# Adaptive-norm transformer block with feed-forward and two further attention mixers

A Trainium2 kernel in Tile, and a series of changes to it. Each change is traced through the code, then its result is given.

`Stream` brings weight blocks in through four `raw` tiles on the sync queue, splits each block whose `kind` is `None` into a rounded high part (ScalarE) and a low remainder (VectorE), and hands the pairs to TensorE, where `mm3` adds three products for a slice of a block. While `st.extra` is set, pairs alternate between its slices and the `hi`/`lo` tags, and `ready` counts the pairs split but not yet taken. The first norm's shift and scale are computed in five steps: `ada0` items in the same stream accumulate on VectorE, put their last block through TensorE into a row, and `step_mod` sums both and writes feature tiles of `XH` and `XL`. `st.limit` keeps the stream from running `ada0` more than one step ahead of `step_mod`. Tracked dependences between instructions and the slots of each tag order the engines; partial sums of the first projection rest in `part`.

## The inputs

The reference program's inputs, by name, type and shape:

~~~text
x: float32 [1, 256, 2048]
c: float32 [1, 2048]
w_ada: float32 [1, 2048, 12288]
b_ada: float32 [1, 12288]
norm1_w: float32 [1, 2048]
w_in: float32 [1, 2048, 8192]
q_norm_w: float32 [1, 128]
k_norm_w: float32 [1, 128]
w_pool: float32 [1, 4, 256, 256]
pool_scale: float32 [1, 1024]
w_a_up: float32 [1, 1024, 2048]
w_b_up: float32 [1, 1024, 2048]
w_o: float32 [1, 2048, 2048]
norm2_w: float32 [1, 2048]
w_ff1: float32 [1, 2048, 8192]
w_ff2: float32 [1, 8192, 2048]
positions_2: int32 [1, 256]
norm_w_2: float32 [2, 2048]
final_norm_w_2: float32 [2048]
a_w_in_2: float32 [1, 2048, 4608]
a_sinks_2: float32 [1, 32]
a_w_out_2: float32 [1, 2048, 2048]
b_w_in_2: float32 [1, 2048, 5728]
b_cmp_k_pos_2: float32 [1, 32, 64]
b_cmp_k_w1_2: float32 [1, 2048, 256]
b_cmp_k_w2_2: float32 [1, 256, 64]
b_cmp_v_pos_2: float32 [1, 32, 64]
b_cmp_v_w1_2: float32 [1, 2048, 256]
b_cmp_v_w2_2: float32 [1, 256, 64]
b_w_out_2: float32 [1, 2048, 2048]
c_w_in_2: float32 [0, 2048, 8192]
c_conv_w_2: float32 [0, 3, 2048]
c_w_out_2: float32 [0, 2048, 2048]
~~~

## The kernel

This version passes the check below. Parts that the changes do not touch are left out, as marked.

~~~python
import math
from contextlib import ExitStack
import numpy as np
import concourse.bass as bass
import concourse.tile as tile
from concourse import mybir
from concourse._compat import with_exitstack
F32 = mybir.dt.float32
F32R = mybir.dt.float32r
I32 = mybir.dt.int32
AF = mybir.ActivationFunctionType
OP = mybir.AluOpType
AX = mybir.AxisListType
S = 256
D = 2048
KT = 16
BIG = 1.0e30
SET_EXP_TANH = 0
SET_LN_EXP = 6
SET_SIN = 9
STEPS = ((0, 2), (2, 2), (4, 4), (8, 4), (12, 4))
class Stream:
    RAW, PARTS, AHEAD = 4, 4, 3
    def __init__(self, nc, pool, items):
        self.nc, self.pool, self.items = nc, pool, items
        self.loaded = self.split = self.used = self.ready = 0
        self.parts = {}
        self.raws = {}
        self.extra = None
        self.pairs = 0
        self.limit = 0
    def _pair(self):
        self.pairs += 1
        if self.extra and self.pairs % 2:
            i = (self.pairs // 2) % (len(self.extra) // 2)
            return self.extra[2 * i:2 * i + 2]
        return self._tile("hi", F32R, self.PARTS), self._tile("lo", F32R, self.PARTS)
    def _tile(self, tag, dt, bufs):
        return self.pool.tile([128, 1024], dt, tag=tag, name=tag, bufs=bufs)
    def _load(self):
        while self.loaded < len(self.items) and self.loaded - self.split < self.RAW:
            key, ap, (a, b), kind = self.items[self.loaded]
            t = self._tile("raw", F32, self.RAW)
            self.nc.sync.dma_start(t[:, : a * b].rearrange("p (a b) -> p a b", a=a), ap)
            self.raws[self.loaded] = t
            self.loaded += 1
    def fill(self):
        self._load()
        while self.split < self.loaded:
            key, ap, (a, b), kind = self.items[self.split]
            if key[0] == "ada0" and key[2] > self.limit:
                break
            if kind is None and self.ready >= (self.AHEAD + (len(self.extra) // 2 if self.extra else 0)):
                break
            t = self.raws.pop(self.split)
            n = a * b
            if kind is None:
                h, l = self._pair()
                self.nc.scalar.activation(h[:, :n], t[:, :n], AF.Copy)
                self.nc.vector.tensor_sub(l[:, :n], t[:, :n], h[:, :n].bitcast(F32))
                self.parts[self.split] = [v[:, :n].rearrange("p (a b) -> p a b", a=a) for v in (h, l)]
                self.ready += 1
            else:
                kind(key, t[:, :n].rearrange("p (a b) -> p a b", a=a))
            self.split += 1
            self._load()
    def next(self, key):
        self.fill()
        while self.items[self.used][3] is not None:
            self.used += 1
        i = self.used
        assert self.items[i][0] == key, (self.items[i][0], key)
        self.used += 1
        self.ready -= 1
        return self.parts.pop(i)
@with_exitstack
def block_kernel(ctx, tc, x, c, w_ada, b_ada, norm1_w, w_in, q_norm_w, k_norm_w, w_pool, pool_scale, w_a_up,
# ... lines 78 to 80 left out
    con = ctx.enter_context(tc.tile_pool(name="con", bufs=1))
    strm = ctx.enter_context(tc.tile_pool(name="strm", bufs=1))
    bigp = ctx.enter_context(tc.tile_pool(name="bigp", bufs=8))
    wk = ctx.enter_context(tc.tile_pool(name="wk", bufs=1))
    ps = ctx.enter_context(tc.tile_pool(name="ps", bufs=1, space=bass.MemoryType.PSUM))
    dram = ctx.enter_context(tc.tile_pool(name="dram", bufs=1, space=bass.MemoryType.DRAM))
    def b16(name, dt=F32R):
        return bigp.tile([128, 4096], dt, tag="b16", name=name)
    def w2(name, dt=F32, n=512):
        t = wk.tile([128, 512], dt, tag="w2", name=name, bufs=8)
        return t[:, :n]
    def small(name, n, dt=F32):
        t = wk.tile([128, 64], dt, tag="s1", name=name, bufs=8)
        return t[:, :n]
    def const(name, n, dt=F32):
        return con.tile([128, n], dt, name=name)
    def mmb(name="mm"):
        return ps.tile([128, 512], F32, tag="mm", name=name, bufs=2)
    def trb(name="tr"):
        return ps.tile([128, 512], F32, tag="tr", name=name, bufs=2)
    def pvb(name="pv"):
        return ps.tile([128, 512], F32, tag="pv", name=name, bufs=1)
    sc3 = ps.tile([128, 3, 512], F32, tag="sc", name="sc3", bufs=1)
    def act_set(i):
        nc.scalar.add_instruction(mybir.InstLoadActFuncSet(
            name=nc.get_next_instruction_name(), act_func_set_id=i, engine=mybir.EngineType.Activation,
            ins=[], outs=[]))
    act = nc.scalar.activation
    dve = nc.vector
    def mm(o, l, r, start=False, stop=False):
        nc.tensor.matmul(o, l, r, start=start, stop=stop, skip_group_check=True)
    def mm3(o, lh, ll, rh, rl, start=False, stop=False):
        mm(o, lh, rh, start=start)
        mm(o, lh, rl)
        mm(o, ll, rh, stop=stop)
    def f(ap):
        return ap.bitcast(F32)
    def split(h, l, src):
        act(h, src, AF.Copy)
        dve.tensor_sub(l, src, f(h))
    def show(name, ap):
        if dbg is not None:
            dbg(nc, name, ap)
    items = []
    def wblock(key, w, r0, nk, c0, nc_, kind=None):
        items.append((key, w[r0 * 128:(r0 + nk) * 128, c0:c0 + nc_].rearrange("(k p) n -> p k n", p=128),
                      (nk, nc_), kind))
    def wgroup(key, w, c0, width, nk=KT, r0=0):
        kb = 1024 // width
        k = 0
        while k < nk:
            m = min(kb, nk - k)
            wblock(key, w, r0 + k, m, c0, width)
            k += m
    wada, win = w_ada[0], w_in[0]
    acc4 = con.tile([128, 1024], F32, name="acc4")
    cc = {}
    ada_late = []
    def ada0(key, t):
        _, vec, stp, q, last = key
        k0, nk = STEPS[stp]
        w = nk * 128
        if q == 0:
            home = acc4 if stp % 2 == 0 else cc["part0"][:, 3072:4096]
            cc["acc0", stp, vec] = home[:, vec * 512:vec * 512 + w]
        if last:
            row = trb("arow")
        for i in range(1024 // w):
            k = q * (1024 // w) + i
            col = cc["c"][:, k:k + 1]
            if last:
                nc.tensor.matmul(row[0:1, :w], col, t[:, i, :], start=(i == 0), stop=(k == 15))
                continue
            acc = cc["acc0", stp, vec]
            if k == 0:
                dve.tensor_scalar(acc, t[:, i, :], col, None, op0=OP.mult)
            else:
                dve.scalar_tensor_tensor(acc, t[:, i, :], col, acc, op0=OP.mult, op1=OP.add)
        if last:
            r = cc["row0", stp, vec] = w2("arow_s", n=w)
            act(r[0:1], row[0:1, :w], AF.Copy)
    def ada1(key, t):
        _, vec, grp, q = key
        acc = acc4[:, (grp % 2) * 512:(grp % 2 + 1) * 512]
        for i in range(2):
            k = q * 2 + i
            col = cc["c"][:, k:k + 1]
            if k == 0:
                dve.tensor_scalar(acc, t[:, i, :], col, None, op0=OP.mult)
            else:
                dve.scalar_tensor_tensor(acc, t[:, i, :], col, acc, op0=OP.mult, op1=OP.add)
        if q == 7:
            ada_row(vec, grp, acc)
    for vec in (2, 4, 3, 5):
        for grp in range(4):
            for q in range(8):
                c0 = vec * D + grp * 512
                ada_late.append((("ada", vec, grp, q),
                                 wada[q * 256:(q + 1) * 256, c0:c0 + 512].rearrange("(k p) n -> p k n", p=128),
                                 (2, 512), ada1))
    def set_blocks(name, cols, pair):
        for g in range(3):
            wblock((name, pair, g), win, pair * 2, 2, cols[g], 512)
    SET1, SET2 = (1024, 1536, 2048), (2560, 0, 512)
    for stp, (k0, nk) in enumerate(STEPS):
        kb = 1024 // (nk * 128)
        for q in range(16 // kb):
            for vec in (0, 1):
                last = q >= 16 // kb - 1
                wblock(("ada0", vec, stp, q, last), wada, q * kb, kb, vec * D + k0 * 128, nk * 128, ada0)
        for pair in range(k0 // 2, (k0 + nk) // 2):
            set_blocks("s1", SET1, pair)
        if k0 + nk == 8:
            for pair in range(4):
                set_blocks("s2", SET2, pair)
    for pair in range(4, 8):
        set_blocks("s2", SET2, pair)
    main = []
    lead = len(items)
    for g in range(4):
        wgroup(("v", g), win, 3072 + 256 * g, 256)
    for g in range(2):
        items.append((("wp", g), w_pool[0, 2 * g:2 * g + 2].rearrange("g (k p) e -> p (g k) e", p=128), (4, 256), None))
    for g in range(8):
        wgroup(("aup", g), w_a_up[0], 256 * g, 256, nk=8)
    for g in range(8):
        wgroup(("ga", g), win, 4096 + 256 * g, 256)
    for g in range(8):
        wgroup(("gb", g), win, 6144 + 256 * g, 256)
        wgroup(("bup", g), w_b_up[0], 256 * g, 256, nk=8)
    for g in range(8):
        wgroup(("wo", g), w_o[0], 256 * g, 256)
    mark = len(items)
    def ff1_items(ch):
        for g in range(8):
            wgroup(("ff1", ch, g), w_ff1[0], ch * 2048 + 256 * g, 256)
    def ff2_items(ch):
        for g in range(8):
            wgroup(("ff2", ch, g), w_ff2[0], 256 * g, 256, r0=ch * 16)
    ff1_items(0)
    for ch in range(4):
        if ch < 3:
            ff1_items(ch + 1)
        ff2_items(ch)
    ffend = len(items)
    awi, bwi = a_w_in[0], b_w_in[0]
    wgroup(("Ak",), awi, 2048, 256)
# ... lines 228 to 248 left out
    for g in range(8):
        wgroup(("Bo", g), b_w_out[0], 256 * g, 256)
    def weave(seq, extra, ratio):
        res, owed, e = [], 0.0, 0
        for it in seq:
            res.append(it)
            owed += ratio
            while owed >= 1.0 and e < len(extra):
                res.append(extra[e])
                e += 1
                owed -= 1.0
        return res, extra[e:]
    part1, rest = weave(items[lead:mark - 8], ada_late[:96], 0.73)
    assert not rest, len(rest)
    part2, rest = weave(items[mark:ffend], ada_late[96:], 0.8)
    assert not rest
    items[lead:ffend] = part1 + items[mark - 8:mark] + part2
    st = Stream(nc, strm, items)
    ident = const("ident", 128)
    identr = const("identr", 128, F32R)
# ... lines 269 to 275 left out
    def rows(ap, n):
        return ap.rearrange("o (k p) -> (o k) p", p=128)
# ... lines 278 to 291 left out
    nsink = const("nsink", 32)
    nc.scalar.dma_start(nsink, bass.AP(tensor=a_sinks.tensor, offset=a_sinks.offset, ap=[[0, 128], [1, 32]]))
    gp = nc.gpsimd
    gp.memset(onesf, 1.0)
    gp.memset(ident, 0.0)
    gp.affine_select(out=ident, in_=ident, compare_op=OP.not_equal, fill=1.0, base=0, pattern=[[-1, 128]],
                     channel_multiplier=1)
    for i, v in enumerate((1e-6, 1e-5, 1.0, 0.0)):
# ... lines 300 to 304 left out
    gp.memset(ctmp, -1.0)
    gp.affine_select(out=ctmp, in_=ctmp, compare_op=OP.is_ge, fill=0.0, base=0, pattern=[[-1, 128]],
                     channel_multiplier=1)
    dve.tensor_copy(negtri, ctmp)
    sbk = b16("sbk", F32)
    sbmask = sbk[:, 0:512]
    gp.memset(sbmask, 1.0)
    for i in range(2):
        gp.affine_select(out=sbmask[:, i * 256:(i + 1) * 256], in_=sbmask[:, i * 256:(i + 1) * 256],
                         compare_op=OP.is_gt, fill=0.0, base=-128 * i, pattern=[[1, 256]], channel_multiplier=-1)
    sbneg = wk.tile([128, 512], F32R, tag="sqa", name="sbneg", bufs=1)
    dve.tensor_scalar(sbneg, sbmask, BIG, -BIG, op0=OP.mult, op1=OP.add)
    cau = const("cau", 256)
    gp.memset(cau, 0.0)
    gp.affine_select(out=cau[:, 128:256], in_=cau[:, 128:256], compare_op=OP.is_ge, fill=BIG, base=0,
                     pattern=[[-1, 128]], channel_multiplier=1)
    band = const("band", 256)
    gp.memset(band, 0.0)
    gp.affine_select(out=band[:, 0:128], in_=band[:, 0:128], compare_op=OP.is_gt, fill=BIG, base=0,
                     pattern=[[1, 128]], channel_multiplier=-1)
    gp.affine_select(out=band[:, 128:256], in_=band[:, 128:256], compare_op=OP.is_ge, fill=BIG, base=0,
                     pattern=[[-1, 128]], channel_multiplier=1)
    cmpm = const("cmpm", 32)
    gp.memset(cmpm, 0.0)
    for t in range(2):
        m = cmpm[:, t * 16:(t + 1) * 16]
        gp.affine_select(out=m, in_=m, compare_op=OP.is_ge, fill=BIG, base=128 * t - 31, pattern=[[-16, 16]],
                         channel_multiplier=1)
        gp.memset(m[:, 15:16], BIG)
# ... lines 334 to 351 left out
    c3 = float(np.float32(round((2 * math.pi - 6.28125) * 2 ** 17) / 2 ** 17))
    for part in (6.0, 0.28125, c3, 2 * math.pi - 6.28125 - c3):
        dve.scalar_tensor_tensor(ang, turns, -part, ang, op0=OP.mult, op1=OP.add)
    dve.tensor_scalar(ang, ang, 3.1415925, -3.1415925, op0=OP.min, op1=OP.max)
    act_set(SET_SIN)
# ... lines 357 to 363 left out
    colb = const("colb", 90)
    tp = trb()
    nc.tensor.transpose(tp[:, 0:128], rows_a, ident)
    act(cola, tp[:, 0:128], AF.Copy)
    nc.tensor.transpose(tp[:, 128:218], rows_b[0:90], ident[0:90, 0:90])
    act(colb, tp[:, 128:218], AF.Copy)
    bada = cola[:, 16:112]
    n1c, n2c = cola[:, 112:128], colb[:, 0:16]
# ... lines 372 to 378 left out
    dve.tensor_scalar(scol, scol, 0.5, None, op0=OP.mult)
    cc["c"] = scol
    dve.tensor_scalar(qnc, qnc, 1.0 / math.sqrt(128.0), None, op0=OP.mult)
    act_set(SET_LN_EXP)
    def rsqrt(dst, sums, scale, eps_i, tmp, tmp2):
        eps = epsc[:, eps_i:eps_i + 1]
        act(dst, sums, AF.Ln, bias=eps, scale=scale)
        dve.tensor_scalar(tmp, sums, scale, (1e-6, 1e-5)[eps_i], op0=OP.mult, op1=OP.add)
        act(dst, dst, AF.Exp, scale=-0.5)
        dve.tensor_mul(tmp2, dst, dst)
        dve.scalar_tensor_tensor(tmp, tmp2, -0.5, tmp, op0=OP.mult, op1=OP.mult)
        dve.scalar_tensor_tensor(dst, tmp, 1.5, dst, op0=OP.add, op1=OP.mult)
    def to_row_bc(dst, col2):
        p = trb()
        for t in range(2):
            nc.tensor.matmul(p[:, t * 128:(t + 1) * 128], col2[:, t:t + 1].to_broadcast([128, 128]), ident,
                             start=True, stop=True)
        act(dst, p[:, 0:256], AF.Copy)
    xT = b16("xT", F32).rearrange("p (k t) -> p k t", k=16)
    XH = b16("XH").rearrange("p (k t) -> p k t", k=16)
    XL = b16("XL").rearrange("p (k t) -> p k t", k=16)
    ex = [b16("ex0"), b16("ex1")]
    st.extra = [t[:, i * 1024:(i + 1) * 1024] for t in ex for i in range(4)]
    cc["part0"] = b16("part0", F32)
    st.fill()
    for t in range(2):
        nc.sync.dma_start(xt3[:, t, :], x[0, t * 128:(t + 1) * 128, :])
    ssp = small("ssp", 8).rearrange("p (t q) -> p t q", t=2)
    for t in range(2):
        for q in range(4):
            act(w2("junk"), xt3[:, t, q * 512:(q + 1) * 512], AF.Square, accum_out=ssp[:, t, q:q + 1])
    ssq = small("ssq", 2)
    dve.tensor_reduce(ssq, ssp, axis=AX.X, op=OP.add)
    r1 = small("r1", 2)
    rsqrt(r1, ssq, 1.0 / D, 0, small("ta", 2), small("tb", 2))
    rbc = const("rbc", 256)
    to_row_bc(rbc, r1)
    for q in range(8):
        p = trb()
        p4 = p.rearrange("p (k t) -> p k t", k=2)
        for i in range(2):
            for t in range(2):
                nc.tensor.transpose(p4[:, i, t * 128:(t + 1) * 128], xt3[:, t, (2 * q + i) * 128:(2 * q + i + 1) * 128],
                                    ident)
        act(xT[:, 2 * q:2 * q + 2, :], p4, AF.Copy)
    xsp = dram.tile([128, 4096], F32, name="xsp")
    gp.dma_start(xsp, xT.rearrange("p k t -> p (k t)"))
    modc = const("modc", 96)
    def modulate(kt, src, acol, shcol, H, L):
        t = w2("mt", n=256)
        dve.scalar_tensor_tensor(t, src, acol, rbc, op0=OP.mult, op1=OP.mult)
        act(H[:, kt, :], t, AF.Identity, bias=shcol)
        dve.scalar_tensor_tensor(L[:, kt, :], t, shcol, f(H[:, kt, :]), op0=OP.add, op1=OP.subtract)
    banks6 = [None]
    def open_banks():
        b = [mmb("a0"), mmb("a1"), sc3[:, 0, :], sc3[:, 1, :], sc3[:, 2, :], pvb("a5")]
        banks6[0] = [a.rearrange("p (j t) -> p j t", j=2) for a in b]
    def set_pair(name, pair, first, last):
        for g in range(3):
            WH, WL = st.next((name, pair, g))
            for i in range(2):
                kt = 2 * pair + i
                for j in range(4):
                    o = banks6[0][2 * g + j // 2][:, j % 2, :]
                    w = slice(j * 128, (j + 1) * 128)
                    mm3(o, WH[:, i, w], WL[:, i, w], XH[:, kt, :], XL[:, kt, :],
                        start=(kt == first and j % 2 == 0), stop=(kt == last))
    def step_mod(stp):
        k0, nk = STEPS[stp]
        p = trb("modp")
        for vec in range(2):
            a = cc.pop(("acc0", stp, vec))
            r = cc.pop(("row0", stp, vec))
            for i in range(nk):
                o = p[:, vec * nk + i:vec * nk + i + 1]
                sl = slice(i * 128, (i + 1) * 128)
                nc.tensor.matmul(o, a[:, sl], onesf[:, 0:1], start=True, stop=False, skip_group_check=True)
                nc.tensor.matmul(o, r[0:1, sl], onesf[0:1, 0:1], start=False, stop=True, skip_group_check=True)
        sh, sc_ = modc[:, k0:k0 + nk], modc[:, 16 + k0:16 + k0 + nk]
        dve.tensor_add(sh, p[:, 0:nk], bada[:, k0:k0 + nk])
        dve.scalar_tensor_tensor(sc_, p[:, nk:2 * nk], 1.0, bada[:, 16 + k0:16 + k0 + nk], op0=OP.add, op1=OP.add)
        dve.tensor_mul(sc_, sc_, n1c[:, k0:k0 + nk])
        for kt in range(k0, k0 + nk):
            modulate(kt, xT[:, kt, :], modc[:, 16 + kt:17 + kt], modc[:, kt:kt + 1], XH, XL)
    part = [cc["part0"], b16("part1", F32)]
    part = [[t[:, i * 512:(i + 1) * 512] for i in range(6)] for t in part]
    open_banks()
    for stp, (k0, nk) in enumerate(STEPS):
        st.limit = stp
        st.fill()
        st.limit = stp + 1
        st.fill()
        step_mod(stp)
        half = 0 if k0 < 8 else 8
        for pair in range(k0 // 2, (k0 + nk) // 2):
            set_pair("s1", pair, half, half + 7)
        if k0 + nk == 8:
            for i in range(6):
                act(part[0][i], banks6[0][i].rearrange("p j t -> p (j t)"), AF.Copy)
            open_banks()
            for pair in range(4):
                set_pair("s2", pair, 0, 7)
            for i in range(6):
                act(part[1][i], banks6[0][i].rearrange("p j t -> p (j t)"), AF.Copy)
            open_banks()
    for i in range(6):
        dve.tensor_add(part[0][i], part[0][i], banks6[0][i].rearrange("p j t -> p (j t)"))
    open_banks()
    for pair in range(4, 8):
        set_pair("s2", pair, 8, 15)
    for i in range(6):
        dve.tensor_add(part[1][i], part[1][i], banks6[0][i].rearrange("p j t -> p (j t)"))
    st.extra = None
    show("XH", XH)
    show("XL", XL)
    if stop == "start":
        return
    def gemm_w(key, nk, H, L, evac, width=256, k0=0):
        o = mmb().rearrange("p (j t) -> p j t", j=2)
        kb = 1024 // width
        for b in range(0, nk, kb):
            WH, WL = st.next(key)
            for i in range(kb):
                kt = b + i
                for j in range(2):
                    w = slice(j * 128, (j + 1) * 128)
                    mm3(o[:, j, :], WH[:, i, w], WL[:, i, w], H[:, k0 + kt, :], L[:, k0 + kt, :],
                        start=(kt == 0 and j == 0), stop=(kt == nk - 1))
            if b + kb >= nk:
                evac(o)
            yield
    def gemm_a(key, H, L, evac, width=256, odd=False, ko=0):
        if width <= 256:
            o1 = mmb().rearrange("p (j n) -> p j n", j=2)
            o = [o1[:, 0, :width], o1[:, 1, :width]]
        else:
            o = [mmb()[:, :width], mmb()[:, :width]]
        kb = 1024 // width
        b = 0
        while b < KT:
            WH, WL = st.next(key)
            m = min(kb, KT - b)
            for i in range(m):
                kt = b + i
                for t in range(2):
                    sl = slice(t, 256, 2) if odd else slice(t * 128, (t + 1) * 128)
                    first = kt == 0 and (t == 0 or width > 256)
                    xh, xl = H[:, kt, sl], L[:, kt, sl]
                    mm(o[t], xh, WH[:, i, :], start=first)
# ... lines 528 to 533 left out
    class Side:
        def __init__(self):
            self.q = []
            self.debt = 0.0
        def add(self, g):
            self.q.append(g)
        def step(self, n=1.0):
            self.debt += n
            while self.q and self.debt >= 1.0:
                self.debt -= 1.0
                try:
                    next(self.q[0])
                except StopIteration:
                    self.q.pop(0)
                    self.debt += 1.0
            if not self.q:
                self.debt = 0.0
        def drain(self):
            while self.q:
                self.step(1.0)
    side = Side()
    def run(gen, rate=1.0):
        for _ in gen:
            side.step(rate)
    modrows = dram.tile([64, 128], F32, name="modrows")
    slot = {2: 0, 4: 1, 3: 2, 5: 3}
    def ada_row(vec, grp, acc):
        h = w2("adh", F32R)
        l = w2("adl", F32R)
        split(h, l, acc)
        p = trb("adr")
        mm(p[0:32, :], onesr, h, start=True)
        mm(p[0:32, :], onesr, l, stop=True)
        row = w2("adrow")
        act(row[0:1, :], p[0:1, :], AF.Copy)
        k = slot[vec] * 16 + grp * 4
        gp.dma_start(modrows[k:k + 4, :].rearrange("(o k) p -> o (k p)", o=1), row[0:1, :])
    def ada_cols(vec):
        r = w2("adc", n=128)
        k = slot[vec] * 16
        gp.dma_start(r[0:16], modrows[k:k + 16, :])
        p = trb("adt")
        nc.tensor.transpose(p[:, 0:16], r[0:16], ident[0:16, 0:16])
        dve.tensor_add(modc[:, vec * 16:(vec + 1) * 16], p[:, 0:16], bada[:, vec * 16:(vec + 1) * 16])
        return modc[:, vec * 16:(vec + 1) * 16]
    qT = b16("qT").rearrange("p (h s t) -> p h s t", h=8, s=2)
    kT = b16("kT").rearrange("p (h s t) -> p h s t", h=8, s=2)
    def head_norm(raw, dst, h, wcol):
        sq = w2("hsq")
        act(sq, raw, AF.Square)
        p = trb("hn")
        nc.tensor.matmul(p, onesf, sq, start=True, stop=True)
        r = w2("hr")
        rsqrt(r, p, 1.0 / 128, 0, sq, w2("ht"))
        dve.scalar_tensor_tensor(raw, raw, wcol, r, op0=OP.mult, op1=OP.mult)
        split(dst[:, h:h + 2, 0, :], dst[:, h:h + 2, 1, :], raw.rearrange("p (j t) -> p j t", j=2))
    for i in range(4):
        head_norm(part[0][i], qT, 2 * i, qnc)
    for i in range(2):
        head_norm(part[0][4 + i], kT, 2 * i, knc)
    for i in range(2):
        head_norm(part[1][i], kT, 4 + 2 * i, knc)
    show("qT", qT)
    show("kT", kT)
    mixf = b16("mix").rearrange("p (s k t) -> p s k t", s=2, k=8)
    invc = sbk[:, 3072:3136]
    for g, w in enumerate((2, 4, 8, 16)):
        for t in range(w - 1):
            gp.memset(invc[:, g * 16 + t:g * 16 + t + 1], 1.0 / (t + 1))
    plt = sbk[:, 1024:1024 + 3 * 544]
    pads = [plt[:, i * 544:(i + 1) * 544].rearrange("p (j t) -> p j t", j=2) for i in range(3)]
    for i in range(3):
        gp.memset(pads[i][:, :, 0:16], 0.0)
    poolp = {}
    def pool_evac(o, g):
        w = (2, 4, 8, 16)[g]
        u = pads[0]
        act(u[:, :, 16:], o.rearrange("p (j t) -> p j t", j=2), AF.Copy)
        a = u
        for l in range(g + 1):
# ... lines 614 to 625 left out
    for g in range(4):
        pool_evac(part[1][2 + g], g)
    show("mixf", mixf)
    vt = b16("vt").rearrange("p (s t c) -> p s t c", s=2, t=2)
    def v_evac(o, g):
        for t in range(2):
            c = slice(g * 256, (g + 1) * 256)
            split(vt[:, 0, t, c], vt[:, 1, t, c], o[t])
    for g in range(4):
        run(gemm_a(("v", g), XH, XL, lambda o, g=g: v_evac(o, g)))
    show("vt", vt)
    if stop == "proj":
        return
    def sb_head(h):
# ... lines 640 to 653 left out
        yield
        for part in spr:
            mm(z, negtri, part)
            mm(z[:, 0:256], nonesr, part[:, 256:512])
        mm(z, identr, sbneg, stop=True)
        a = w2("sba")
# ... lines 660 to 672 left out
    def mix_evac(o, g):
        for j in range(2):
            kt = 2 * g + j
            col = pscol[:, kt:kt + 1]
            act(mixf[:, 0, kt, :], o[:, j, :], AF.Identity, scale=col)
            dve.scalar_tensor_tensor(mixf[:, 1, kt, :], o[:, j, :], col, f(mixf[:, 0, kt, :]), op0=OP.mult,
                                     op1=OP.subtract)
    for gg in range(2):
        WH, WL = st.next(("wp", gg))
        for g2 in range(2):
            g = 2 * gg + g2
            o = mmb().rearrange("p (j t) -> p j t", j=2)
            for kt in range(2):
                for j in range(2):
                    w = slice(j * 128, (j + 1) * 128)
                    mm3(o[:, j, :], WH[:, 2 * g2 + kt, w], WL[:, 2 * g2 + kt, w], mixf[:, 0, 2 * g + kt, :],
                        mixf[:, 1, 2 * g + kt, :], start=(kt == 0 and j == 0), stop=(kt == 1))
            mix_evac(o, g)
            side.step(1.0)
    ya = b16("ya", F32).rearrange("p (k t) -> p k t", k=16)
    def copy_evac(o, dst):
        act(dst, o, AF.Copy)
    for g in range(8):
        run(gemm_w(("aup", g), 8, mixf[:, 0], mixf[:, 1], lambda o, g=g: copy_evac(o, ya[:, 2 * g:2 * g + 2, :])),
# ... lines 697 to 703 left out
    def ga_evac(o, g):
        t = w2("ta").rearrange("p (j t) -> p j t", j=2)
        act(t, o, AF.Tanh, scale=0.5)
        y = ya[:, 2 * g:2 * g + 2, :]
        dve.scalar_tensor_tensor(y, t, 1.0, y, op0=OP.add, op1=OP.mult)
    for g in range(8):
        run(gemm_w(("ga", g), KT, XH, XL, lambda o, g=g: ga_evac(o, g)))
    MH = b16("MH").rearrange("p (k t) -> p k t", k=16)
    ML = b16("ML").rearrange("p (k t) -> p k t", k=16)
    def gb_evac(o, g):
        cc["tb"] = w2("tb").rearrange("p (j t) -> p j t", j=2)
        act(cc["tb"], o, AF.Tanh, scale=0.5)
    def yb_evac(o, g):
        t = cc["tb"]
        y = ya[:, 2 * g:2 * g + 2, :]
        dve.scalar_tensor_tensor(t, t, 1.0, o, op0=OP.add, op1=OP.mult)
        dve.tensor_add(y, y, t)
        split(MH[:, 2 * g:2 * g + 2, :], ML[:, 2 * g:2 * g + 2, :], y)
    for g in range(8):
        run(gemm_w(("gb", g), KT, XH, XL, lambda o, g=g: gb_evac(o, g)))
        run(gemm_w(("bup", g), 8, qT[:, :, 0, :], qT[:, :, 1, :], lambda o, g=g: yb_evac(o, g)))
    show("MH", MH)
# ... lines 726 to 732 left out
    def sq_add(key, v):
        t = w2("sq").rearrange("p (j t) -> p j t", j=2)
        act(t, v, AF.Square)
        if key not in accs:
            accs[key] = wk.tile([128, 512], F32, tag="sqa", name="sqa", bufs=1).rearrange("p (j t) -> p j t", j=2)
            dve.tensor_copy(accs[key], t)
        else:
            dve.tensor_add(accs[key], accs[key], t)
    def wo_evac(o, g):
        for j in range(2):
            kt = 2 * g + j
            dve.scalar_tensor_tensor(xr[:, kt, :], o[:, j, :], g1[:, kt:kt + 1], xr[:, kt, :], op0=OP.mult, op1=OP.add)
        sq_add("n2", xr[:, 2 * g:2 * g + 2, :])
# ... lines 746 to 753 left out
    def feature_sums(key):
        a = accs.pop(key)
        t = w2("sqs", n=256)
        dve.tensor_add(t, a[:, 0, :], a[:, 1, :])
        return t
    act_set(SET_LN_EXP)
    def row_rsqrt(t, eps_i):
        p = trb("rs")
        nc.tensor.matmul(p[:, 0:256], onesf, t, start=True, stop=True)
        rsqrt(rbc, p[:, 0:256], 1.0 / D, eps_i, w2("ra", n=256), w2("rb", n=256))
    row_rsqrt(feature_sums("n2"), 0)
# ... lines 765 to 770 left out
    def ff1_evac(o, ch, g):
        if g == 0:
            fs[ch] = (b16("fH").rearrange("p (k t) -> p k t", k=16), b16("fL").rearrange("p (k t) -> p k t", k=16))
        t = w2("ft").rearrange("p (j t) -> p j t", j=2)
        act(t, o, AF.Relu)
        dve.tensor_mul(t, t, t)
        split(fs[ch][0][:, 2 * g:2 * g + 2, :], fs[ch][1][:, 2 * g:2 * g + 2, :], t)
    def run_ff1(ch):
        for g in range(8):
            run(gemm_w(("ff1", ch, g), KT, H2, L2, lambda o, g=g: ff1_evac(o, ch, g)))
    def norm_operand(g, src, col, H, L):
        for j in range(2):
            kt = 2 * g + j
            act(H[:, kt, :], src[:, j, :], AF.Identity, scale=col[:, kt:kt + 1])
            dve.scalar_tensor_tensor(L[:, kt, :], src[:, j, :], col[:, kt:kt + 1], f(H[:, kt, :]), op0=OP.mult,
                                     op1=OP.subtract)
    HA = {}
    x2sp = dram.tile([8, 128, 512], F32, name="x2sp")
    def ff2_evac(o, ch, g, g2):
        for j in range(2):
            kt = 2 * g + j
            dve.scalar_tensor_tensor(xr[:, kt, :], o[:, j, :], g2[:, kt:kt + 1], xr[:, kt, :], op0=OP.mult, op1=OP.add)
        if ch == 3:
            if g == 0:
                HA["H"] = b16("HA").rearrange("p (k t) -> p k t", k=16)
                HA["L"] = b16("LA").rearrange("p (k t) -> p k t", k=16)
            v = xr[:, 2 * g:2 * g + 2, :]
            sq_add("na", v)
            norm_operand(g, v, nac, HA["H"], HA["L"])
            gp.dma_start(x2sp[g], v.rearrange("p j t -> p (j t)"))
    run_ff1(0)
    g2 = None
    for ch in range(4):
        if ch < 3:
            run_ff1(ch + 1)
        if g2 is None:
            g2 = ada_cols(5)
        for g in range(8):
            run(gemm_w(("ff2", ch, g), KT, fs[ch][0], fs[ch][1],
                       lambda o, g=g, ch=ch: ff2_evac(o, ch, g, g2)))
        fs.pop(ch)
    show("x2", xr)
    if stop == "x2":
# ... lines 814 to 816 left out
    def token_norm(key, even_odd):
        act_set(SET_LN_EXP)
        t = feature_sums(key)
        p = trb("tn")
        for i in range(2):
            nc.tensor.matmul(p[:, 256 + i:257 + i], t[:, i * 128:(i + 1) * 128], onesf[:, 0:1], start=True, stop=True)
# ... lines 823 to 830 left out
    def rope(v):
# ... lines 832 to 843 left out
        dve.tensor_add(x2, x2, c2)
    def roped_twice(o, col):
        t = acc4.rearrange("p (t h r d) -> p t h r d", t=2, h=4, r=2)
        for i in range(2):
            src = o[i].rearrange("p (h d) -> p h d", h=4)[:, :, None, :].to_broadcast([128, 4, 2, 64])
            act(t[:, i], src, AF.Identity, scale=col[:, i:i + 1])
        rope(t[:, :, :, 0, :])
        dve.tensor_copy(t[:, :, :, 1, 0:16], t[:, :, :, 0, 0:16])
        return t
    def twice_transposed(t, hp):
        p = trb("dup").rearrange("p (h t) -> p h t", h=2)
        for n in range(2):
            for i in range(2):
                nc.tensor.transpose(p[:, n, i * 128:(i + 1) * 128],
                                    t[:, i, 2 * hp + n].rearrange("p r d -> p (r d)"), ident)
        return p
    def v_split(o, H, L, col):
        for i in range(2):
            act(H[:, i, :], o[i], AF.Identity, scale=col[:, i:i + 1])
            dve.scalar_tensor_tensor(L[:, i, :], o[i], col[:, i:i + 1], f(H[:, i, :]), op0=OP.mult, op1=OP.subtract)
    def q_evac(o, dst, ncol):
        t = roped_twice(o, ncol)
        for hp in range(2):
            p = twice_transposed(t, hp)
            d = dst[:, 2 * hp:2 * hp + 2, :]
            act(d, p, AF.Copy)
            dve.tensor_sub(d[64:128], p[64:128], f(d[64:128]))
    def z_evac(o, u):
        zr = w2("zr").rearrange("p (j t) -> p j t", j=2)
        s_ = fslot("s", u, 3).rearrange("p (j t) -> p j t", j=2)
        dve.tensor_mul(zr, o, rbc[:, None, :].to_broadcast([128, 2, 256]))
        act(s_, zr, AF.Tanh, scale=0.5)
        dve.scalar_tensor_tensor(s_, s_, 1.0, zr, op0=OP.add, op1=OP.mult)
    def o_evac(o, t, u):
        o = o.rearrange("p (h t) -> p h t", h=4)
        d = fslot("o", u, 2).rearrange("p (j t) -> p j t", j=2)[:, :, t * 128:(t + 1) * 128]
        act(d[0:64], o[0:64, 0:4:2, :], AF.Copy)
        dve.tensor_copy(d[64:128], o[0:64, 1:4:2, :])
    def combine(u, OH, OL):
        t = w2("og")
        dve.scalar_tensor_tensor(t, fslot("o", u, 2), 0.5, fslot("s", u, 3), op0=OP.mult, op1=OP.mult)
        k = slice(2 * u, 2 * u + 2)
        split(OH[:, k, :], OL[:, k, :], t.rearrange("p (j t) -> p j t", j=2))
    def fslot(kind, u, n):
        i = {"s": 0, "o": 3}[kind] + u % n
        return fx["t"][:, i * 512:(i + 1) * 512]
    fx = {}
    def mixer_groups(which, HX, LX, q_slots, ncol, unit, rate):
        done, gated, joined = set(), set(), set()
        def join():
            for u in sorted(done & gated - joined):
                combine(u, *outs(which))
                joined.add(u)
        def task(u):
            yield from unit(u)
            done.add(u)
            join()
        def q_end(o, g):
            while g >= len(q_slots) and g - len(q_slots) not in done:
                side.step(1.0)
            q_evac(o, q_slots[g % len(q_slots)], ncol)
        def z_end(o, g):
            while g >= 3 and g - 3 not in joined:
                side.step(1.0)
            z_evac(o, g)
            gated.add(g)
            join()
# ... lines 911 to 917 left out
        return outs(which)
    def ttr(dst, src, mask, init, acc):
        dve.tensor_tensor_reduce(out=dst, in0=src, in1=mask, scale=1.0, scalar=init, op0=OP.add, op1=OP.min,
                                 accum_out=acc)
    HA_, LA_ = HA["H"], HA["L"]
# ... lines 923 to 933 left out
    def pt():
        i = ring["i"]
        ring["i"] = (i + 1) % len(ring["t"])
        return ring["t"][i]
    def ak_evac(o):
        t = roped_twice(o, rcol)
        for hp in range(2):
            p = twice_transposed(t, hp)
            split(aK[:, 0, 2 * hp:2 * hp + 2, :], aK[:, 1, 2 * hp:2 * hp + 2, :], p)
    run(gemm_a(("Ak",), HA_, LA_, ak_evac))
    run(gemm_a(("Av",), HA_, LA_, lambda o: v_split(o, aV[:, 0], aV[:, 1], rcol)))
    OG = {}
    bank = {"i": 0}
    def outs(key):
        if key not in OG:
            OG[key] = (b16("OH").rearrange("p (k t) -> p k t", k=16), b16("OL").rearrange("p (k t) -> p k t", k=16))
        return OG[key]
# ... lines 951 to 1004 left out
    OH, OL = mixer_groups("A", HA_, LA_, qst, nq, a_unit, RATE_A)
    show("AOH", OH)
    show("AOL", OL)
    HB = {}
    x3sp = dram.tile([8, 128, 512], F32, name="x3sp")
# ... lines 1010 to 1026 left out
    def fetch(src, g):
        if g < 8:
            held[g] = w2("held")
            gp.dma_start(held[g], src[g])
# ... lines 1031 to 1036 left out
    HB_, LB_ = HB["H"], HB["L"]
# ... lines 1038 to 1052 left out
    ring.update(i=0, t=[vb[:, 3104:3616], kcb[:, 3168:3680],
                        wk.tile([128, 512], F32R, tag="sqa", name="pts", bufs=1), w2("ptw", F32R)])
# ... lines 1055 to 1084 left out
    def bk_evac(o, br):
        t = roped_twice(o, rcol)
        for hp in range(2):
            p = twice_transposed(t, hp)
            for n in range(2):
                for i in range(2):
                    c0 = 272 * i + 128 * br
                    k = Kc[2 * hp + n]
                    src = p[:, n, i * 128:(i + 1) * 128]
                    split(k[:, 0, c0:c0 + 128], k[:, 1, c0:c0 + 128], src)
    gates = fx["t"][:, 3584:3776].rearrange("p (t c) -> p t c", t=2)
    def bvw_evac(o):
        v_split([o[0][:, 0:256], o[1][:, 0:256]], bVw[:, 0], bVw[:, 1], rcol)
        hr = small("hr2", 2)
        dve.tensor_scalar(hr, rcol, 0.5, None, op0=OP.mult)
        for i in range(2):
            act(gates[:, i, :], o[i][:, 256:352], AF.Tanh, scale=hr[:, i:i + 1])
        dve.tensor_scalar(gates, gates, 0.5, 0.5, op0=OP.mult, op1=OP.add)
# ... lines 1103 to 1108 left out
    def hidden(which, key):
        oh, ol = opnd[which]
        o = mmb("hid")[0:60, 0:256]
        for b in range(4):
            WH, WL = st.next(key)
# ... lines 1114 to 1163 left out
    def b_unit(u):
        g = u // 2
        q = qst2[u % 2]
        K = Kc[g]
# ... lines 1168 to 1173 left out
        def dst(t, br, i):
            if br == 0:
                return Pc[:, t, i, 0:16]
            return P0[:, i, br - 1, :] if t == 0 else P1[i][:, br - 1, :]
# ... lines 1178 to 1219 left out
        for n in range(7):
# ... lines 1221 to 1228 left out
            if n > 0:
# ... lines 1230 to 1237 left out
                V = (bVs, bVw)[br]
# ... lines 1239 to 1243 left out
    OH, OL = mixer_groups("B", HB_, LB_, qst2, nq, b_unit, RATE_B)
# ... lines 1245 to 1251 left out
    def bo_evac(o, g):
        c_ = slice(g * 256, (g + 1) * 256)
        xv = held.pop(g).rearrange("p (t c) -> p t c", t=2)
        for t in range(2):
            dve.tensor_add(xv[:, t, :], o[t], xv[:, t, :])
            act(x4[:, t, c_], xv[:, t, :], AF.Square, accum_out=fsq[:, t, g:g + 1])
        dve.tensor_mul(x4[:, :, c_], xv, fnb[:, None, c_].to_broadcast([128, 2, 256]))
        fetch(x3sp, g + 2)
# ... lines 1260 to 1274 left out
RATE_A = 1.2
RATE_B = 1.9
_INS = ['x', 'c', 'w_ada', 'b_ada', 'norm1_w', 'w_in', 'q_norm_w', 'k_norm_w', 'w_pool', 'pool_scale', 'w_a_up',
# ... lines 1278 to 1280 left out
_OUTS = [((1, 256, 2048), 'float32')]
def kernel(**inputs):
# ... lines 1283 to 1286 left out
    for name in _INS:
        a = np.ascontiguousarray(inputs[name])
        arrays[f"in_{name}_dram"] = a
        args.append(nc.dram_tensor(f"in_{name}_dram", a.shape, mybir.dt.from_np(a.dtype), kind="ExternalInput").ap())
    for i, (shape, dtype) in enumerate(_OUTS):
        dt = mybir.dt.from_np(np.dtype(dtype))
        args.append(nc.dram_tensor(f"out_{i}_dram", shape, dt, kind="ExternalOutput").ap())
# ... lines 1294 to 1298 left out
~~~

## The check

Each version is built for the chip and then run in the instruction-level simulator with its race detector on. The run must end, and the outputs must be finite and agree with the reference within bounds. A version can fail by a data race (a PSUM bank conflict among them), a semaphore race, a deadlock, NaN or inf, wrong values, a read of memory that it has not written, or a refusal by the build. The simulator fills memory that was never written with NaN and refuses most reads of bytes that still belong to an earlier tile. Tile gives a tile its slot at its first write; tiles of one tag take their slots in the order in which the code first writes them, while other ready work may be reordered; a deadlock over slots is found when the kernel is built.

## Change 1, to the kernel above

~~~diff
--- before.py
+++ after.py
@@ -28,7 +28,6 @@
         self.raws = {}
         self.extra = None
         self.pairs = 0
-        self.limit = 0
     def _pair(self):
         self.pairs += 1
         if self.extra and self.pairs % 2:
@@ -48,8 +47,6 @@
         self._load()
         while self.split < self.loaded:
             key, ap, (a, b), kind = self.items[self.split]
-            if key[0] == "ada0" and key[2] > self.limit:
-                break
             if kind is None and self.ready >= (self.AHEAD + (len(self.extra) // 2 if self.extra else 0)):
                 break
             t = self.raws.pop(self.split)
@@ -157,7 +154,8 @@
             else:
                 dve.scalar_tensor_tensor(acc, t[:, i, :], col, acc, op0=OP.mult, op1=OP.add)
         if last:
-            r = cc["row0", stp, vec] = w2("arow_s", n=w)
+            o = (512, 3136)[vec]
+            r = cc["row0", stp, vec] = sbk[:, o:o + w]
             act(r[0:1], row[0:1, :w], AF.Copy)
     def ada1(key, t):
         _, vec, grp, q = key
@@ -464,9 +462,6 @@
     part = [[t[:, i * 512:(i + 1) * 512] for i in range(6)] for t in part]
     open_banks()
     for stp, (k0, nk) in enumerate(STEPS):
-        st.limit = stp
-        st.fill()
-        st.limit = stp + 1
         st.fill()
         step_mod(stp)
         half = 0 if k0 < 8 else 8
~~~

The change removes the `limit` gate from `Stream` and the step loop, and `ada0` now copies each row into fixed columns of `sbk` instead of a `w2` tile. Two things are to be checked: whether the columns of `sbk` given to rows are disjoint from `sbmask`, `pads` and `invc`, and whether each step's row and accumulators keep their values until `step_mod` reads them.

`sbk` has 4096 columns. `sbmask` is 0:512, `plt` runs from 1024 to 1024 + 3 * 544 = 2656, and `invc` is 3072:3136. A row has `w` of 256 or 512, so `vec` 0 stays inside 512:1024 and `vec` 1 inside 3136:3648. The ranges are disjoint.

Without the gate `fill` stops only at a `kind is None` item once `ready` is 3 + 8 // 2 = 7. The first `st.fill()` therefore runs 8 `ada0` items of step 0, 3 pairs, 8 items of step 1, 3 pairs, all 16 items of step 2 and one more pair. Steps 0 and 2 are both even, so both accumulate in `acc4`. Step 2's `tensor_scalar` at `k == 0` overwrites 0:256 and 512:768, which held step 0's sums. The row columns of step 0 are overwritten as well, by step 1 and then step 2.

`step_mod(0)` follows all of this in the code. Its matmul on `a` comes first and meets the lost accumulator; the one on `r` then meets the lost row. The shift and scale of feature tiles 0 and 1 are wrong.

Verdict: it gives wrong values.

Result: the version gave wrong values.

~~~text
output 0 (1, 256, 2048): relative error 1.182e+00 (under 2e-2 is asked for); farthest at (0, 164, 346): -30.618682861328125 for 15.981995582580566
~~~

## Change 2, to the kernel above

~~~diff
--- before.py
+++ after.py
@@ -141,8 +141,7 @@
         k0, nk = STEPS[stp]
         w = nk * 128
         if q == 0:
-            home = acc4 if stp % 2 == 0 else cc["part0"][:, 3072:4096]
-            cc["acc0", stp, vec] = home[:, vec * 512:vec * 512 + w]
+            cc["acc0", stp, vec] = w2("acc0", n=w)
         if last:
             row = trb("arow")
         for i in range(1024 // w):
~~~

The change gives each `ada0` accumulator its own `w2` tile named `acc0`, in place of halves of `acc4` and columns 3072:4096 of `cc["part0"]`. Two things are to be checked: whether the eight `w2` slots cover the `acc0` and `arow_s` tiles held until `step_mod` plus the `junk` and `mt` tiles, and whether every `acc0` is fully accumulated before `step_mod` pops it.

The first `st.fill()` runs with `limit` 0, so it writes two `acc0` and two `arow_s` tiles and stops at step 1. Four slots remain for `junk`, which nothing reads. Iteration `stp` raises the limit to `stp + 1` before `step_mod(stp)`, so two steps wait at most: 2 * (2 + 2) = 8 tiles. `step_mod(stp)`'s matmuls are the last readers of four of them and need only a `modp` bank; the `arow` banks ahead of it in `tr` drain into `arow_s` tiles already counted. Those four slots then serve `mt`, whose readers need no further `w2` tile.

In `items` a step's `ada0` blocks stand before its `s1` blocks. Step 0 runs in the first fill. Steps 1, 2 and 4 run in the fills of iterations 0, 1 and 3, one iteration ahead. Step 3 follows 24 pairs, so with a cap of 7 it runs in the 18th `next`, in iteration 2's `s2` loop. Every `acc0` is thus complete in the code before its `cc.pop`, and read-after-write dependences on the tile order the matmuls behind it.

Verdict: it passes the check.

Result: the version passed the check.

## Change 3, to the kernel above

~~~diff
--- before.py
+++ after.py
@@ -460,7 +460,7 @@
         dve.tensor_mul(sc_, sc_, n1c[:, k0:k0 + nk])
         for kt in range(k0, k0 + nk):
             modulate(kt, xT[:, kt, :], modc[:, 16 + kt:17 + kt], modc[:, kt:kt + 1], XH, XL)
-    part = [cc["part0"], b16("part1", F32)]
+    part = [b16("part0", F32), b16("part1", F32)]
     part = [[t[:, i * 512:(i + 1) * 512] for i in range(6)] for t in part]
     open_banks()
     for stp, (k0, nk) in enumerate(STEPS):
~~~

The change makes `part[0]` a new `b16` tile, while `ada0` goes on using `cc["part0"]` for the accumulators of odd steps. Two things are to be checked: whether the eight `b16` slots let `part0` and `part1` be first written beside the other live tiles, and whether the accumulators in `cc["part0"]` stay intact until `step_mod` has read them.

Of the tiles whose `b16` call is printed, seven have been written by the end of iteration 2's `s1` pairs: `sbk`, `ex0`, `ex1`, `xT`, `XH`, `XL` and `cc["part0"]`. The new `part0` is the eighth. `part1` is the ninth, and its copy waits for a slot. `cc["part0"]` has its last reader in `step_mod(3)`, whose matmuls need the `ada0` sums and rows of step 3 and a `modp` bank, which follows step 4's `arow` banks in `tr`. The blocks before these take pair slots that the `s1` and `s2` matmuls of iteration 2 free, and those matmuls fill their banks without `part1`. Only the third `open_banks()` set waits for that copy, and `step_mod(3)` uses none of it. So `cc["part0"]` is released and `part1` gets its slot.

Step 1 accumulates in 3072:4096 during iteration 0 and is read by `step_mod(1)`. Step 3 is held back until `st.limit` becomes 3 in iteration 2, after that read, and is itself read by `step_mod(3)`. The bank copies now go to the new tile, so nothing else writes `cc["part0"]`.

Verdict: it passes the check.

Result: the version passed the check.

## Change 4, on top of change 2

~~~diff
--- before.py
+++ after.py
@@ -18,6 +18,7 @@
 SET_EXP_TANH = 0
 SET_LN_EXP = 6
 SET_SIN = 9
+PE_ROWS = (1, 1, 1, 1, 1)
 STEPS = ((0, 2), (2, 2), (4, 4), (8, 4), (12, 4))
 class Stream:
     RAW, PARTS, AHEAD = 4, 4, 3
@@ -28,7 +29,6 @@
         self.raws = {}
         self.extra = None
         self.pairs = 0
-        self.limit = 0
     def _pair(self):
         self.pairs += 1
         if self.extra and self.pairs % 2:
@@ -48,8 +48,6 @@
         self._load()
         while self.split < self.loaded:
             key, ap, (a, b), kind = self.items[self.split]
-            if key[0] == "ada0" and key[2] > self.limit:
-                break
             if kind is None and self.ready >= (self.AHEAD + (len(self.extra) // 2 if self.extra else 0)):
                 break
             t = self.raws.pop(self.split)
@@ -136,28 +134,37 @@
     acc4 = con.tile([128, 1024], F32, name="acc4")
     cc = {}
     ada_late = []
-    def ada0(key, t):
-        _, vec, stp, q, last = key
+    def ada_step(stp):
         k0, nk = STEPS[stp]
         w = nk * 128
-        if q == 0:
-            cc["acc0", stp, vec] = w2("acc0", n=w)
-        if last:
-            row = trb("arow")
-        for i in range(1024 // w):
-            k = q * (1024 // w) + i
-            col = cc["c"][:, k:k + 1]
-            if last:
-                nc.tensor.matmul(row[0:1, :w], col, t[:, i, :], start=(i == 0), stop=(k == 15))
-                continue
-            acc = cc["acc0", stp, vec]
-            if k == 0:
-                dve.tensor_scalar(acc, t[:, i, :], col, None, op0=OP.mult)
-            else:
-                dve.scalar_tensor_tensor(acc, t[:, i, :], col, acc, op0=OP.mult, op1=OP.add)
-        if last:
-            r = cc["row0", stp, vec] = w2("arow_s", n=w)
-            act(r[0:1], row[0:1, :w], AF.Copy)
+        kb = 1024 // w
+        home = acc4 if stp % 2 == 0 else cc["part0"][:, 3072:4096]
+        accs_ = [home[:, v * 512:v * 512 + w] for v in range(2)]
+        rows_ = [None, None]
+        for q in range(16 // kb):
+            for vec in range(2):
+                i = cc["ring"] = (cc["ring"] + 1) % 4
+                t = cc["arings"][:, i * 1024:(i + 1) * 1024].rearrange("p (a b) -> p a b", a=kb)
+                c0 = vec * D + k0 * 128
+                nc.sync.dma_start(t, wada[q * kb * 128:(q + 1) * kb * 128, c0:c0 + w].rearrange("(k p) n -> p k n", p=128))
+                pe = q >= 16 // kb - PE_ROWS[stp]
+                if pe and rows_[vec] is None:
+                    rows_[vec] = trb("arow")
+                for j in range(kb):
+                    k = q * kb + j
+                    col = cc["c"][:, k:k + 1]
+                    if pe:
+                        nc.tensor.matmul(rows_[vec][0:1, :w], col, t[:, j, :],
+                                         start=(k == 16 - kb * PE_ROWS[stp]), stop=(k == 15))
+                    elif k == 0:
+                        dve.tensor_scalar(accs_[vec], t[:, j, :], col, None, op0=OP.mult)
+                    else:
+                        dve.scalar_tensor_tensor(accs_[vec], t[:, j, :], col, accs_[vec], op0=OP.mult, op1=OP.add)
+        for vec in range(2):
+            r = w2("arow_s", n=w)
+            act(r[0:1], rows_[vec][0:1, :w], AF.Copy)
+            rows_[vec] = r
+        cc["mod", stp] = accs_, rows_
     def ada1(key, t):
         _, vec, grp, q = key
         acc = acc4[:, (grp % 2) * 512:(grp % 2 + 1) * 512]
@@ -182,11 +189,6 @@
             wblock((name, pair, g), win, pair * 2, 2, cols[g], 512)
     SET1, SET2 = (1024, 1536, 2048), (2560, 0, 512)
     for stp, (k0, nk) in enumerate(STEPS):
-        kb = 1024 // (nk * 128)
-        for q in range(16 // kb):
-            for vec in (0, 1):
-                last = q >= 16 // kb - 1
-                wblock(("ada0", vec, stp, q, last), wada, q * kb, kb, vec * D + k0 * 128, nk * 128, ada0)
         for pair in range(k0 // 2, (k0 + nk) // 2):
             set_blocks("s1", SET1, pair)
         if k0 + nk == 8:
@@ -396,10 +398,12 @@
     xT = b16("xT", F32).rearrange("p (k t) -> p k t", k=16)
     XH = b16("XH").rearrange("p (k t) -> p k t", k=16)
     XL = b16("XL").rearrange("p (k t) -> p k t", k=16)
-    ex = [b16("ex0"), b16("ex1")]
-    st.extra = [t[:, i * 1024:(i + 1) * 1024] for t in ex for i in range(4)]
+    cc["arings"] = b16("arings", F32)
+    cc["ring"] = 0
+    ex = b16("ex")
+    st.extra = [ex[:, i * 1024:(i + 1) * 1024] for i in range(4)]
     cc["part0"] = b16("part0", F32)
-    st.fill()
+    ada_step(0)
     for t in range(2):
         nc.sync.dma_start(xt3[:, t, :], x[0, t * 128:(t + 1) * 128, :])
     ssp = small("ssp", 8).rearrange("p (t q) -> p t q", t=2)
@@ -446,8 +450,7 @@
         k0, nk = STEPS[stp]
         p = trb("modp")
         for vec in range(2):
-            a = cc.pop(("acc0", stp, vec))
-            r = cc.pop(("row0", stp, vec))
+            a, r = [v[vec] for v in cc["mod", stp]]
             for i in range(nk):
                 o = p[:, vec * nk + i:vec * nk + i + 1]
                 sl = slice(i * 128, (i + 1) * 128)
@@ -463,11 +466,10 @@
     part = [[t[:, i * 512:(i + 1) * 512] for i in range(6)] for t in part]
     open_banks()
     for stp, (k0, nk) in enumerate(STEPS):
-        st.limit = stp
-        st.fill()
-        st.limit = stp + 1
         st.fill()
         step_mod(stp)
+        if stp + 1 < len(STEPS):
+            ada_step(stp + 1)
         half = 0 if k0 < 8 else 8
         for pair in range(k0 // 2, (k0 + nk) // 2):
             set_pair("s1", pair, half, half + 7)
~~~

The change moves the `ada0` work out of the stream into `ada_step`, which loads through `arings`, and cuts `st.extra` to one tile. Two things are to be checked: whether each step's accumulators in `acc4` or `cc["part0"]` last until `step_mod` reads them, and whether `_pair` never returns a pair of `st.extra` whose earlier contents `set_pair` has still to read.

`ada_step(stp + 1)` stands directly after `step_mod(stp)` in the loop, and `ada_step(0)` before it. Steps 0, 2 and 4 use `acc4`; steps 1 and 3 use columns 3072:4096 of `cc["part0"]`, beyond the 3072 that `part[0]` takes. Before any step writes a home, the earlier step with the same home has been read. `ada1` also writes `acc4`, but stands behind 48 pairs, long after `step_mod(4)`. The accumulators last.

`st.extra` now has four slices, which is two pairs, so `_pair` uses `i = (self.pairs // 2) % 2`, and the cap on `ready` is 3 + 4 // 2 = 5. Iteration 0's `st.fill()` starts at `ready` 0 and splits pairs 1 to 5 before any `next`. Pair 1 gets index 0, pair 3 index 1, and pair 5 index 0 again. Three odd pairs are unread at once on two places.

So `("s1", 1, 1)` is written over `("s1", 0, 0)`. `set_pair("s1", 0, ...)` then pops the views of pair 1 and multiplies with the weights of pair 5. Pair 7 does the same to pair 3. The projections are wrong.

Verdict: it gives wrong values.

Result: the version gave wrong values.

~~~text
output 0 (1, 256, 2048): relative error 1.396e+00 (under 2e-2 is asked for); farthest at (0, 103, 589): 20.605661392211914 for -31.123489379882812
~~~

## Change 5, to the kernel above

~~~diff
--- before.py
+++ after.py
@@ -157,7 +157,8 @@
             else:
                 dve.scalar_tensor_tensor(acc, t[:, i, :], col, acc, op0=OP.mult, op1=OP.add)
         if last:
-            r = cc["row0", stp, vec] = w2("arow_s", n=w)
+            o = (512, 3136)[vec]
+            r = cc["row0", stp, vec] = sbk[:, o:o + w]
             act(r[0:1], row[0:1, :w], AF.Copy)
     def ada1(key, t):
         _, vec, grp, q = key
~~~

The change stores each `ada0` row in fixed columns of `sbk`, one range per `vec`, in place of a fresh `w2` tile. Two things are to be checked: whether each step's row in `sbk` is read by `step_mod` before a later step's `ada0` writes those columns, and whether those columns are disjoint from `sbmask`, `pads` and `invc`.

Iteration `stp` sets `st.limit = stp + 1` and calls `st.fill()` before `step_mod(stp)`. The first `st.fill()`, with limit 0, leaves step 0's rows in 512:768 and 3136:3392. In iteration 0 the limit becomes 1, and the fill runs all eight `ada0` items of step 1. Their `last` blocks execute `act(r[0:1], row[0:1, :w], AF.Copy)` into the same columns, because the offset depends on `vec` alone and `w` is 256 in both steps. Only then does `step_mod(0)` pop `r`, a view of columns that now hold step 1's row.

Steps 1 and 3 lose their rows in the same way to steps 2 and 4. The accumulators alternate between `acc4` and `cc["part0"]` and stay right, so each damaged sum joins one step's accumulator to another step's row.

`sbmask` is 0:512, `pads` lie in 1024:2656 and `invc` in 3072:3136, while the rows lie within 512:1024 and 3136:3648. Those are disjoint. The shift and scale of feature tiles 0 and 1 are already wrong from the overwritten row.

Verdict: it gives wrong values.

Result: the version gave wrong values.

~~~text
output 0 (1, 256, 2048): relative error 1.111e+00 (under 2e-2 is asked for); farthest at (0, 54, 1370): 18.737184524536133 for -22.57328987121582
~~~

## Change 6, to the kernel above

~~~diff
--- before.py
+++ after.py
@@ -48,8 +48,6 @@
         self._load()
         while self.split < self.loaded:
             key, ap, (a, b), kind = self.items[self.split]
-            if key[0] == "ada0" and key[2] > self.limit:
-                break
             if kind is None and self.ready >= (self.AHEAD + (len(self.extra) // 2 if self.extra else 0)):
                 break
             t = self.raws.pop(self.split)
~~~

The change removes from `fill` the test that stops at an `ada0` item whose step is above `limit`. Two things are to be checked: whether the eight `w2` slots cover the `arow_s` tiles waiting for `step_mod` together with `junk`, and whether accumulators in `acc4` and `cc["part0"]` are read by `step_mod` before `ada0` of a later step writes the same columns.

Without the test, `fill` stops only at a `kind is None` item when `ready` has reached 3 + 8 // 2 = 7. The first `st.fill()` runs the `ada0` items of step 0, 3 pairs, those of step 1, 3 pairs, the 16 of step 2, and one more pair. Each step leaves two `arow_s` tiles, so six of the eight `w2` slots are held. Two remain for `junk`, which has no reader and gives its slot back after the write. The slots suffice.

`home` is `acc4` whenever `stp % 2 == 0`. Step 0 accumulated in columns 0:256 and 512:768. In the same `st.fill()`, step 2 has `w` 512, and its `tensor_scalar` at `k == 0` writes 0:512 and 512:1024. `step_mod(0)` comes later in the code, so its matmuls on `a` depend on step 2's last accumulation.

`step_mod(0)` therefore adds step 2's first 256 column sums to step 0's own row and to `bada` for tiles 0 and 1. Feature tiles 0 and 1 of `XH` and `XL` carry a wrong shift and scale into every projection.

Verdict: it gives wrong values.

Result: the version gave wrong values.

~~~text
output 0 (1, 256, 2048): relative error 1.132e+00 (under 2e-2 is asked for); farthest at (0, 216, 425): 28.370702743530273 for -18.600788116455078
~~~

## Change 7, on top of change 2

~~~diff
--- before.py
+++ after.py
@@ -28,7 +28,6 @@
         self.raws = {}
         self.extra = None
         self.pairs = 0
-        self.limit = 0
     def _pair(self):
         self.pairs += 1
         if self.extra and self.pairs % 2:
@@ -48,8 +47,6 @@
         self._load()
         while self.split < self.loaded:
             key, ap, (a, b), kind = self.items[self.split]
-            if key[0] == "ada0" and key[2] > self.limit:
-                break
             if kind is None and self.ready >= (self.AHEAD + (len(self.extra) // 2 if self.extra else 0)):
                 break
             t = self.raws.pop(self.split)
@@ -393,12 +390,6 @@
             nc.tensor.matmul(p[:, t * 128:(t + 1) * 128], col2[:, t:t + 1].to_broadcast([128, 128]), ident,
                              start=True, stop=True)
         act(dst, p[:, 0:256], AF.Copy)
-    xT = b16("xT", F32).rearrange("p (k t) -> p k t", k=16)
-    XH = b16("XH").rearrange("p (k t) -> p k t", k=16)
-    XL = b16("XL").rearrange("p (k t) -> p k t", k=16)
-    ex = [b16("ex0"), b16("ex1")]
-    st.extra = [t[:, i * 1024:(i + 1) * 1024] for t in ex for i in range(4)]
-    cc["part0"] = b16("part0", F32)
     st.fill()
     for t in range(2):
         nc.sync.dma_start(xt3[:, t, :], x[0, t * 128:(t + 1) * 128, :])
@@ -412,6 +403,7 @@
     rsqrt(r1, ssq, 1.0 / D, 0, small("ta", 2), small("tb", 2))
     rbc = const("rbc", 256)
     to_row_bc(rbc, r1)
+    xT = b16("xT", F32).rearrange("p (k t) -> p k t", k=16)
     for q in range(8):
         p = trb()
         p4 = p.rearrange("p (k t) -> p k t", k=2)
@@ -422,12 +414,16 @@
         act(xT[:, 2 * q:2 * q + 2, :], p4, AF.Copy)
     xsp = dram.tile([128, 4096], F32, name="xsp")
     gp.dma_start(xsp, xT.rearrange("p k t -> p (k t)"))
+    XH = b16("XH").rearrange("p (k t) -> p k t", k=16)
+    XL = b16("XL").rearrange("p (k t) -> p k t", k=16)
     modc = const("modc", 96)
     def modulate(kt, src, acol, shcol, H, L):
         t = w2("mt", n=256)
         dve.scalar_tensor_tensor(t, src, acol, rbc, op0=OP.mult, op1=OP.mult)
         act(H[:, kt, :], t, AF.Identity, bias=shcol)
         dve.scalar_tensor_tensor(L[:, kt, :], t, shcol, f(H[:, kt, :]), op0=OP.add, op1=OP.subtract)
+    ex = [b16("ex0"), b16("ex1")]
+    st.extra = [t[:, i * 1024:(i + 1) * 1024] for t in ex for i in range(4)]
     banks6 = [None]
     def open_banks():
         b = [mmb("a0"), mmb("a1"), sc3[:, 0, :], sc3[:, 1, :], sc3[:, 2, :], pvb("a5")]
@@ -459,13 +455,10 @@
         dve.tensor_mul(sc_, sc_, n1c[:, k0:k0 + nk])
         for kt in range(k0, k0 + nk):
             modulate(kt, xT[:, kt, :], modc[:, 16 + kt:17 + kt], modc[:, kt:kt + 1], XH, XL)
-    part = [cc["part0"], b16("part1", F32)]
+    part = [b16("part0", F32), b16("part1", F32)]
     part = [[t[:, i * 512:(i + 1) * 512] for i in range(6)] for t in part]
     open_banks()
     for stp, (k0, nk) in enumerate(STEPS):
-        st.limit = stp
-        st.fill()
-        st.limit = stp + 1
         st.fill()
         step_mod(stp)
         half = 0 if k0 < 8 else 8
~~~

The change removes the `limit` gate, creates the `b16` tiles later, and sets `st.extra` only after the first `st.fill()`. Two things are to be checked: whether `_pair`, with `st.extra` set midway, keeps every unread pair intact within its slots, and whether `junk` and later `w2` tiles can get slots while `acc0` and `arow_s` tiles wait for `step_mod`.

`st.extra` is `None` in the first `st.fill()`, so pairs 1 to 3 take `hi` and `lo` tiles. Iteration 0's fill has a cap of 7: pair 4 takes the fourth tile, pair 5 takes `extra[4:6]`, and pair 6 asks for a fifth `hi`. That tile waits until `set_pair("s1", 0, ...)` has read pair 1, so nothing unread is overwritten.

The first fill has a cap of 3 and no gate. It runs step 0's `ada0` items, three pairs, and step 1's items. Two `acc0` and two `arow_s` per step hold all eight `w2` slots, and `junk` is next in the tag. A slot returns only after `step_mod(0)`'s matmuls, which write `modp`. In `tr`, the `p` of `to_row_bc(rbc, r1)` is first written before `modp`, and it needs `r1`, hence `ssq`, `ssp` and the `junk` activations. The circle is closed.

Iteration 0's fill would also ask `w2` for step 2's `acc0` before `step_mod(0)`, but `junk` stands earlier in that tag's order.

Verdict: it deadlocks.

Result: the version deadlocked.

~~~text
DeadlockException: Deadlock detected!
Tile junk_329 (needed by I-330, InstActivation from kernel.py::399) is waiting for a slot of tag 'w2' of pool 'wk' (bufs=8); all of that tag's slots are held by acc0_196, acc0_203, acc0_270, acc0_277, arow_s_239, arow_s_248, arow_s_313, arow_s_322.
Tile hi_432 (needed by I-434, InstActivation from kernel.py::56) is waiting for a slot of tag 'hi' (without tag= or offset=, a tile's tag is its name) of pool 'strm' (bufs=4); all of that tag's slots are held by hi_252, hi_258, hi_264, hi_422.
Tile raw_430 (needed by I-431, InstDMACopy from kernel.py::43) is waiting for a slot of tag 'raw' (without tag= or offset=, a tile's tag is its name) of pool 'strm' (bufs=4); all of that tag's slots are held by raw_306, raw_315, raw_324, raw_426.
[cut]
~~~

## Change 8, to the kernel above

~~~diff
--- before.py
+++ after.py
@@ -48,14 +48,13 @@
         self._load()
         while self.split < self.loaded:
             key, ap, (a, b), kind = self.items[self.split]
-            if key[0] == "ada0" and key[2] > self.limit:
-                break
-            if kind is None and self.ready >= (self.AHEAD + (len(self.extra) // 2 if self.extra else 0)):
+            if kind is None and self.ready >= self.AHEAD:
                 break
             t = self.raws.pop(self.split)
             n = a * b
             if kind is None:
-                h, l = self._pair()
+                h = self._tile("hi", F32R, self.PARTS)
+                l = self._tile("lo", F32R, self.PARTS)
                 self.nc.scalar.activation(h[:, :n], t[:, :n], AF.Copy)
                 self.nc.vector.tensor_sub(l[:, :n], t[:, :n], h[:, :n].bitcast(F32))
                 self.parts[self.split] = [v[:, :n].rearrange("p (a b) -> p a b", a=a) for v in (h, l)]
~~~

The change removes the `limit` test from `fill`, caps `ready` at `AHEAD`, and takes every split pair from the `hi` and `lo` tags instead of `_pair`. Two things are to be checked: whether `step_mod` reads each accumulator in `acc4` and `cc["part0"]` before a later step's `ada0` overwrites it, and whether four `hi` and `lo` slots cover all unread pairs.

A `kind is None` item now stops `fill` at `ready >= 3`, and nothing stops an `ada0` item. An `ada0` block behind p pairs therefore runs once p - 3 pairs have been popped. Step 1 stands behind 3 and runs in the first `st.fill()`, into `cc["part0"]`. Step 2 stands behind 6: it runs in iteration 1's fill, after `step_mod(0)` read `acc4`. Step 3 stands behind 24: 21 pops put it in iteration 2's `s2` loop, after `step_mod(1)`. Step 4 stands behind 30: 27 pops put it among iteration 3's `set_pair` calls, after `step_mod(2)`. `ada1` stands behind more than 48, while `step_mod(4)` comes after 30 pops. Every accumulator is read before its columns are reused.

`set_pair` issues all matmuls of one pair before the following `next`. When that `next` calls `fill`, two pairs are unread and a third is split. Three unread pairs fit the four slots of `hi` and `lo`, and a further tile takes the slot of a pair whose readers stand earlier in the code. The first `st.fill()` leaves four `arow_s` tiles, so `junk` has four of the eight `w2` slots.

Verdict: it passes the check.

Result: the version passed the check.

## Change 9, on top of change 2

~~~diff
--- before.py
+++ after.py
@@ -48,8 +48,6 @@
         self._load()
         while self.split < self.loaded:
             key, ap, (a, b), kind = self.items[self.split]
-            if key[0] == "ada0" and key[2] > self.limit:
-                break
             if kind is None and self.ready >= (self.AHEAD + (len(self.extra) // 2 if self.extra else 0)):
                 break
             t = self.raws.pop(self.split)
~~~

The change removes from `fill` the test that stops at an `ada0` item whose step is above `limit`, with accumulators in `w2` tiles. Two things are to be checked: whether the eight `w2` slots can serve `junk` while `acc0` and `arow_s` tiles wait for `step_mod`, and whether the two `tr` slots can pass from `arow` to `modp` in first-write order.

The cap on `ready` is 7 and only `kind is None` items obey it, so the first `st.fill()` goes through the `ada0` items of steps 0, 1 and 2. In `w2` the first writes are two `acc0` and two `arow_s` for step 0 and the same four for step 1, which makes eight. The ninth is step 2's first `acc0`, and `junk` comes behind it. All eight holders wait for `step_mod`, so neither gets a slot until `step_mod(0)`'s matmuls run.

Those matmuls write `modp`, a `tr` tile. Step 2's two `arow` tiles are first written earlier in that tag, from blocks with `q` 7. `raw` has four slots, holding step 2's blocks `q` 0 and `q` 1 for both `vec`. The `q` 0 blocks are read by the `tensor_scalar` that first writes each `acc0`, and the `q` 1 blocks by the accumulation after it.

So `acc0` waits for `modp`, `modp` for `arow`, `arow` for a `raw` load, and the load for `acc0`. The circle is closed and the build stops.

Verdict: it deadlocks.

Result: the version deadlocked.

~~~text
DeadlockException: Deadlock detected!
Tile acc0_344 (needed by I-345, InstTensorScalarPtr from kernel.py::153) is waiting for a slot of tag 'w2' of pool 'wk' (bufs=8); all of that tag's slots are held by acc0_202, acc0_209, acc0_272, acc0_279, arow_s_245, arow_s_254, arow_s_315, arow_s_324.
Tile raw_347 (needed by I-348, InstDMACopy from kernel.py::44) is waiting for a slot of tag 'raw' (without tag= or offset=, a tile's tag is its name) of pool 'strm' (bufs=4); all of that tag's slots are held by raw_326, raw_332, raw_336, raw_342.
If the tiles on a line above must be live at the same time, raise bufs= for their tag or give some of them another tag.
  line 1291, in kernel: with tile.TileContext(nc) as tc:
~~~
